# A change to a kernel

A Trainium2 kernel in raw Bass. Each change is traced through the code before it is run; then its result is given, and at the end why.

## The inputs

From the reference program:

~~~python
D_MODEL = 1024
BATCH = 1
SEQ = 1024
DEPTH = 2
GRID_W = 64
CTX_LEN = 256
F32 = jnp.float32
ALPHA = (2.0 * DEPTH) ** 0.25
BETA = (8.0 * DEPTH) ** -0.25
LN_EPS = 1e-5
NORM_EPS = 1e-6
NEG = -1e30
GLA_HEADS = 4
GLA_DK = 64
GLA_DV = 128
GLA_RANK = 16
GLA_TAU = 16.0
GLA_CHUNK = 64
NA_HEADS = 8
NA_DH = 64
NA_KH = 8
NA_KW = 16
ML_HEADS = 4
ML_DQK = 64
ML_DV = 128
ML_CHUNK = 64
SW_HEADS = 8
SW_KV_HEADS = 2
SW_DH = 64
SW_WINDOW = 128
SW_BLOCK = 128
ROPE_BASE = 10000.0
GLA_W = GLA_HEADS * GLA_DV
NA_W = NA_HEADS * NA_DH
ML_W = ML_HEADS * ML_DV
SW_W = SW_HEADS * SW_DH
EVEN_SPLITS = (GLA_HEADS * GLA_DK, GLA_HEADS * GLA_DK, GLA_W, GLA_W, 2 * GLA_RANK, NA_W, NA_W, NA_W, NA_W)
ODD_SPLITS = (ML_HEADS * ML_DQK, ML_HEADS * ML_DQK, ML_W, ML_W, 4 * ML_HEADS, SW_W, SW_KV_HEADS * SW_DH, SW_KV_HEADS * SW_DH, SW_W)
EVEN_IN = sum(EVEN_SPLITS)
ODD_IN = sum(ODD_SPLITS)
EVEN_OUT = GLA_W + NA_W
ODD_OUT = ML_W + SW_W
N_EVEN = (DEPTH + 1) // 2
N_ODD = DEPTH // 2
def setup_inputs(seed: int = 0) -> dict:
    key = jax.random.key(seed)
    ks = jax.random.split(key, 20)
    def nrm(k, shape, scale):
        return jax.random.normal(k, shape, F32) * scale
    ml_base = jnp.stack([jnp.full((ML_HEADS,), -1.0, F32), jnp.linspace(3.0, 6.0, ML_HEADS, dtype=F32)])
    return {
        'x': nrm(ks[0], (BATCH, SEQ, D_MODEL), 1.0),
        'c': nrm(ks[1], (BATCH, D_MODEL), 1.0),
        'ctx': nrm(ks[2], (BATCH, CTX_LEN, D_MODEL), 1.0),
        'c_ctx': nrm(ks[3], (D_MODEL,), 1.0),
        'w_ada': nrm(ks[4], (DEPTH, D_MODEL, 3 * D_MODEL), 0.5 * D_MODEL ** -0.5),
        'b_ada': nrm(ks[5], (DEPTH, 3 * D_MODEL), 0.02),
        'ln_g': 1.0 + nrm(ks[6], (DEPTH, D_MODEL), 0.02),
        'ln_b': nrm(ks[7], (DEPTH, D_MODEL), 0.02),
        'w_in_even': nrm(ks[8], (N_EVEN, D_MODEL, EVEN_IN), D_MODEL ** -0.5),
        'w_out_even': nrm(ks[9], (N_EVEN, EVEN_OUT, D_MODEL), BETA * EVEN_OUT ** -0.5),
        'gla_gate_w': nrm(ks[10], (N_EVEN, 2, GLA_RANK, GLA_HEADS * GLA_DK), GLA_RANK ** -0.5),
        'gla_gate_b': 2.0 + nrm(ks[11], (N_EVEN, 2, GLA_HEADS * GLA_DK), 0.1),
        'gla_norm_g': 1.0 + nrm(ks[12], (N_EVEN, GLA_W), 0.02),
        'na_rpb': nrm(ks[13], (N_EVEN, NA_HEADS, 2 * NA_KH - 1, 2 * NA_KW - 1), 0.1),
        'w_in_odd': nrm(ks[14], (N_ODD, D_MODEL, ODD_IN), D_MODEL ** -0.5),
        'w_out_odd': nrm(ks[15], (N_ODD, ODD_OUT, D_MODEL), BETA * ODD_OUT ** -0.5),
        'ml_gate_b': ml_base[None, None] + nrm(ks[16], (N_ODD, 2, 2, ML_HEADS), 0.1),
        'ml_norm_g': 1.0 + nrm(ks[17], (N_ODD, ML_W), 0.02),
        'sw_sink': nrm(ks[18], (N_ODD, SW_HEADS), 0.5),
    }
def setup_inputs(seed=0):
    import zlib
    import numpy as np
    out = dict(_drawn_inputs(seed))
    spreads = {}
    factors = {'ctx': 3.936,
     'c_ctx': 3.433,
     'b_ada': 6.716,
     'gla_gate_w': 4.282,
     'gla_gate_b': 8.0,
     'gla_norm_g': 38.57,
     'na_rpb': 64.0,
     'ml_norm_g': 60.042,
     'sw_sink': 64.0}
    for name, (base, spread) in spreads.items():
        noise = np.random.default_rng([zlib.crc32(name.encode()), seed]).standard_normal(out[name].shape)
        drawn = base * np.exp(spread * noise) if base else spread * noise
        out[name] = jnp.asarray(drawn.astype(out[name].dtype))
    for name, factor in factors.items():
        out[name] = (out[name] * factor).astype(out[name].dtype)
    return out
~~~

## The kernel

This version passes the check below. Parts that the changes do not touch are left out, as marked.

~~~python
from collections import namedtuple
from contextlib import ExitStack
import numpy as np
import concourse.bass as bass
from concourse import mybir
ALU = mybir.AluOpType
ACT = mybir.ActivationFunctionType
AX_X = mybir.AxisListType.X
F32 = mybir.dt.float32
P = 128
D = 1024
KT = D // P
LAT = 1024
CTX = 256
T = CTX + LAT
NT = T // P
# ... lines 17 to 22 left out
CHUNK = 64
GRID_W = 64
ROWS = LAT // GRID_W
DH = 64
QSCALE = DH ** -0.5
# ... lines 28 to 44 left out
VG = 8 * 3 + CT
GATE_ROWS = 64
WBUFS = 5
CHUNKS_ALL = [(0, CTX), (CTX, 512), (CTX + 512, 512)]
CHUNKS_LAT = CHUNKS_ALL[1:]
# ... lines 50 to 55 left out
CONST_W = _off
# ... lines 57 to 104 left out
    out, done, other = [], 0, 0
# ... lines 106 to 130 left out
    slots, passed, done, out = sum(s[0] != "softmax" for s in main), 0, 0, []
# ... lines 132 to 138 left out
def project(kind, dest, chunks):
    out = []
    for t0, n in chunks:
        bank, stage = Slot(), Slot()
        out += [("mm", kind, dest, t0, n, bank, stage, part) for part in range(4)]
        if dest in ("rq", "kk") and t0 >= CTX:
            out.append(("rope", kind, dest, t0, n, Slot(), stage))
    if dest == "v":
        out += [("vgather", kind[1], g, Slot()) for g in range(-(-VG // 4))]
    return out
# ... lines 149 to 151 left out
def values(group, j):
    return project((group, j, "v0"), "vt", [(t0, 2 * P) for t0 in range(0, T, 2 * P)])
# ... lines 154 to 161 left out
        turns = [("ptrans", *named(x), g) for g in range(len(turn_groups(named(x)[1])))] if 0 <= x < n else []
# ... lines 163 to 171 left out
    out, at = [], 0
    for j in range(4):
        last = j == 3
# ... lines 175 to 177 left out
        at = to
# ... lines 179 to 212 left out
def ada(l, tiles):
    out = []
    for x in range(0, len(tiles), 4):
        fs = tuple(tiles[x:x + 4])
# ... lines 217 to 225 left out
def norm(l, ci):
# ... lines 227 to 230 left out
    for f in range(KT + 1):
        if f < KT:
            out.append(("scale", l, ci, f))
        if f and l == 0:
            out.append(("next", ci, f - 1))
    return out
def qkv(group, j, chunks_q=CHUNKS_ALL):
    out = []
    for w in ("q", "k", "v") if group == "na" else ("q", "k"):
        out += project((group, j, w), w, chunks_q if w == "q" else CHUNKS_ALL)
    return out if group == "na" else out + values(group, j)
def between(products, extra):
    ends = [i + 1 for i, s in enumerate(products)
            if s[0] != "mm" and (i + 1 == len(products) or products[i + 1][0] == "mm")
            or s[0] == "mm" and s[7] == 3 and (i + 1 == len(products) or products[i + 1][0] == "mm")]
    out, at, used = [], 0, 0
    for n, e in enumerate(ends):
        out += products[at:e]
        at = e
        while used < (n + 1) * len(extra) // len(ends):
            out.append(extra[used])
# ... lines 252 to 264 stand in the diff
    fills = [between(qkv("na", j + 1), ada(1, range(8 * j, 8 * j + 8))) for j in range(3)] + [sum(gates[9:18], [])]
    s += attention(0, fills, [sum(gates[3 * j:3 * j + 3], []) for j in range(3)])
    s += sum(gates[18:], [])
    s += out_projection(0, 0, CHUNKS_ALL[:2])
    rest = out_projection(0, 1, CHUNKS_ALL[2:])
    s += rest[:7] + [("column_sum", 0, 0), ("column_sum", 0, 1)] + interleave(norm(0, 0) + norm(0, 1), rest[7:])
    ready, rest = [], []
    for kind, dest, chunks in ((("gates",), "gates", CHUNKS_ALL), (("ml", 0, "q"), "q", CHUNKS_LAT),
                               (("ml", 0, "k"), "k", CHUNKS_ALL)):
        ready += project(kind, dest, chunks[:-1])
        rest += project(kind, dest, chunks[-1:])
        if dest == "gates":
            rest.append(("rows",))
    s += ready[:8] + [("column_sum", 0, 2)] + interleave(norm(0, 2), ready[8:]) + rest
    s += values("ml", 0)
    s += [("rows_exp",)]
    s += [("rows_turn", t, Slot()) for t in range(NT)]
    fill = project(("ml", 1, "q"), "q", CHUNKS_LAT) + project(("ml", 1, "k"), "k", CHUNKS_ALL)
    fill += values("ml", 1)
# ... lines 284 to 295 left out
    for st in s:
# ... lines 297 to 304 left out
        at = {"mm": 5, "rope": 5, "ada": 3, "ada_turn": 3, "lin_turn": 2, "rows_turn": 2, "vgather": 3}.get(st[0])
        if at is not None and st[at] is not None:
            fresh = st[at] not in banks
            st[at] = banks.setdefault(st[at], len(banks))
            if fresh:
                u = st[at]
                b = 0 if single is not None else 1 - max(newest, key=lambda k: BANK_TURN[k]) if newest else 0
                BANK_OF[u], FORMER[u] = b, newest.get(b)
                newest[b], BANK_TURN[b] = u, u
        if st[0] in ("mm", "rope"):
            staged = st[2] == "gate" or (st[2] in ("rq", "kk") and st[3] >= CTX)
            st[6] = stages.setdefault(st[6], len(stages)) if staged else None
        out.append(tuple(st))
# ... lines 318 to 327 stand in the diff
RESID = [s for s in SCHEDULE if s[0] == "mm" and s[2] == "out" and s[7] == 0]
RESID_AT = {(s[1][1], s[1][2], s[3]): i for i, s in enumerate(RESID)}
STAGED = {s[6]: s for s in SCHEDULE if s[0] == "mm" and s[7] == 0 and s[6] is not None}
def pair_slot(kind):
    order = [("gla", 0), ("gla", 1), ("na", 0), ("na", 1), ("na", 2), ("na", 3), ("ml", 0), ("ml", 1),
             ("sw", 0), ("sw", 1), ("sw", 2), ("sw", 3)]
    n = order.index(kind[:2])
    return n % 2, (order[n - 2] if n >= 2 else None)
def readers(pair):
    if pair[0] in ("gla", "ml"):
        return [("lin_pe", pair[0] == "ml", pair[1]), ("lin_dve", pair[0] == "ml", pair[1])]
    return [("att_pe", int(pair[0] == "sw"), pair[1])]
def before(uid, n=1):
# ... lines 341 to 343 left out
def turn_banks():
    out, newest = {}, {}
    for s in SCHEDULE:
        if s[0] == "ptrans":
# ... lines 348 to 351 left out
def turned_by(uid, hh):
    return max(g for g, group in enumerate(turn_groups(unit_of(uid))) for item in group if item and item[0] == hh)
class Counts:
    def __init__(self, known, sems):
        self.known, self.sems, self.now, self.new = known, sems, {}, {}
    def up(self, name, *keys, by=1):
        self.now[name] = self.now.get(name, 0) + by
        for key in keys:
            assert key not in self.new, key
            self.new[key] = (name, self.now[name])
        return self.sems[name], by
    def at(self, key):
        name, value = self.known[key] if self.known is not None else ("vector_done", 1)
# ... lines 365 to 371 stand in the diff
    with ExitStack() as stack:
        def sb(name, shape):
            return stack.enter_context(nc.sbuf_tensor(name, shape, F32))
        def bank(name, n=1):
            return stack.enter_context(nc.psum_tensor(name, [P, n * 512], F32))
        sems = {n: stack.enter_context(nc.semaphore(n)) for n in SEMS}
        c = Counts(known, sems)
        at, up = c.at, c.up
        hT = sb("hT", [P, KT, T])
        yT = sb("yT", [P, KT, T])
        weights = sb("weights", [P, WBUFS, KT, P])
        pair = sb("pair", [P, 2, 2 * T + VG * P])
        kvT = sb("kvT", [P, T])
        kvV = sb("kvV", [P, NT, P])
        consts = sb("consts", [P, CONST_W])
        tables = sb("tables", [P, max(TABLES_W, 2 * BIAS)])
        cols = sb("cols", [P, COLS_W])
        mods = sb("mods", [P, 2, 24, 2])
        vstage = sb("vstage", [P, 2, 512])
        work = sb("work", [P, 4100 + 2 * T + P + 512])
        gate_w = sb("gate_w", [P, 512])
# ... lines 393 to 397 left out
        SC = bank("scores", 2)
# ... lines 399 to 401 left out
        TP = [turned[:, 0:512], turned[:, 512:1024]]
        OV = mixed[:, 0:512]
        MI = mixed[:, 512:1024]
        PJ = [bank("proj0"), mixed[:, 1024:1536]]
# ... lines 406 to 412 left out
        def pq(slot):
            return pair[:, slot, 0:T]
        def pk(slot):
# ... lines 416 to 475 left out
        def lin(at, n=2):
# ... lines 477 to 507 left out
        state = [work[:, 26 * P + d * VW:26 * P + (d + 1) * VW] for d in range(2)]
        osum = [work[:, 26 * P + 2 * VW:26 * P + 2 * VW + 512], work[:, 6788:7300]]
        x_stage = [work[:, 0:512], work[:, 512:1024]]
        sq_stage = [work[:, 1024:1536], work[:, 1536:2048]]
        mean_neg, rstd = work[:, 2048:2560], work[:, 2560:3072]
        def two(ap):
            return ap.rearrange("p (h n) -> p h n", h=2)
        def y_tiles(q):
            lo, hi = q["t"]
            y = yT[:, 2 * q["p"]:2 * q["p"] + 2, :].rearrange("p h (t n) -> p h t n", n=P)
            return y[:, :, lo:hi + 1:hi - lo, :]
        def chunk_no(t0):
            return [x[0] for x in CHUNKS_ALL].index(t0)
        def sum_bank(t0):
            return [SC[:, 0:512], SC[:, 512:1024], TP[0][:, :]][chunk_no(t0)]
# ... lines 523 to 533 stand in the diff
            return order[n - 1] if n else None
        def total(t0, n):
            return kvV[:, :, :].rearrange("p t n -> p (t n)")[:, t0:t0 + n]
        def tail(l, ci):
            return (l, ci) == (1, 2)
        def square_bank(ci):
            return [MI, OV, TP[1]][ci]
        def step_before(q, first=0, by=1):
            n = q["p"] * (NT - first) + q["i"] - first - by
            return None if n < 0 else (q["l"], n // (NT - first), n % (NT - first) + first)
        def first_wanted(l):
            return CT if l else 0
        block = stack.enter_context(nc.Block())
        @block.sync
        def _(sp):
            for name, dst, src in (("cols", cols[:, :], a["cols"]), ("ident", consts[:, 0:P], a["consts"][:, 0:P])):
                sp.dma_start(dst, src).then_inc(*up(f"{name}_loaded", ("loaded", name), by=16))
            sent = [0, 0]
            def load_weights(upto):
                while sent[0] < min(upto, len(PLAN)):
                    n = sent[0]
                    if n >= WBUFS:
                        sp.wait_ge(*at(("weight_used", n - WBUFS)))
                    sp.dma_start(weights[:, n % WBUFS, :, :], a["weights"][n]).then_inc(
                        *up(f"weight_loaded{n % WBUFS}", ("weight", n), by=16))
                    sent[0] += 1
            def load_bias(j, hh):
                if j >= 1:
                    sp.wait_ge(*at(("softmax_dve", ("att", 0, j - 1, 7))))
                sp.dma_start(tables[:, hh * BIAS:(hh + 1) * BIAS], a["bias"][2 * j + hh]).then_inc(
                    *up(f"bias_loaded{hh}", ("bias", j, hh), by=16))
# ... lines 565 to 584 stand in the diff
                        if i >= 2:
                            sp.wait_ge(*at(("resid_used", i - 2)))
                        if f == 0 and t0 == (CTX if l else 0):
                            sp.wait_ge(*at(("att_pe", l, 3)))
                            sp.wait_ge(*at(("y_turned", l, 7)))
                            if l:
                                for ci in range(1, 3):
                                    sp.wait_ge(*at(("spill", ci)))
                        src = a["x1T"] if l else a["xT"]
                        sp.dma_start(x_stage[i % 2][:, 0:n], src[f, :, t0:t0 + n]).then_inc(
                            *up(f"residual_loaded{i % 2}", ("resid", i), by=16))
                        sent[1] += 1
                    if s[2] != "lr":
                        load_weights(WEIGHT_AT[s[1]] + WBUFS)
# ... lines 599 to 602 left out
                if s[0] == "centre" and s[1:] == (0, 0, 0):
                    sp.wait_ge(*at(("softmax_dve", ("att", 0, 3, 7))))
                    sp.dma_start(tables[:, 0:TABLES_W], a["tables"]).then_inc(*up("tables_loaded", ("tables",), by=16))
            for ci in range(3):
                sp.wait_ge(*at(("spill", ci)))
            sp.wait_ge(*at(("stored", 1)))
            sp.wait_ge(*at(("stored", 2)))
        @block.tensor
        def _(pe):
            def done(ins, *keys):
                ins.then_inc(*up("tensor_done", *keys))
# ... lines 614 to 636 stand in the diff
                pe.wait_ge(*at(("total", l, KT - 1, t0)))
                done(nc.tensor.matmul(sum_bank(t0)[:, 0:n], const("ones"), total(t0, n), start=True, stop=True,
                                      skip_group_check=True), ("sum", l, t0))
            def s_mm(kind, dest, t0, n, u, stage, part):
                w = WEIGHT_AT.get(kind)
                src = yT if dest == "out" else hT
                if part == 0:
                    pe.wait_ge(*at(("lr_loaded",) if dest == "lr" else ("weight", w)))
                    wait_bank(pe, u)
                    if dest == "vt":
                        pe.wait_ge(*at(("weight", w + 1)))
                    if dest == "gates":
                        pe.wait_ge(*at(("h1", chunk_no(t0))))
                    if dest == "out" and kind[2] == 0:
                        for f in range(KT):
                            early = early_gate(kind[1], f)
                            pe.wait_ge(*at(("y_turned", kind[1], f) if early else ("gated", kind[1], f, t0)))
                if dest in ("vt", "vv"):
                    runs = [(x, k) for x in range(n // P) for k in range(KT)]
                    lo, hi = sorted((w % WBUFS, (w + 1) % WBUFS))
                    for x, k in runs[part * len(runs) // 4:(part + 1) * len(runs) // 4]:
                        tokens = hT[:, k, t0 + x * P:t0 + (x + 1) * P]
                        if dest == "vt":
                            last = nc.tensor.matmul(PJ[BANK_OF[u]][:, 2 * x * P:2 * (x + 1) * P], tokens,
                                                    weights[:, lo:hi + 1:hi - lo, k, :], start=(k == 0), stop=(k == KT - 1))
                        else:
                            last = nc.tensor.matmul(PJ[BANK_OF[u]][:, x * P:(x + 1) * P], tokens,
                                                    weights[:, w % WBUFS, k, :], start=(k == 0), stop=(k == KT - 1))
                    if part == 3:
                        used = [w, w + 1] if dest == "vt" else [w]
                        done(last, ("proj", u), *[("weight_used", x) for x in used if LAST_CHUNK[kind] == t0])
# ... lines 668 to 675 stand in the diff
                        continue
                    last = nc.tensor.matmul(PJ[BANK_OF[u]][:, 0:n], weights[:, w % WBUFS, k, :], src[:, k, t0:t0 + n],
                                            start=(k == 0), stop=(k == KT - 1))
                if part == 3:
                    done(last, ("proj", u), *([("weight_used", "lr" if dest == "lr" else w)] if LAST_CHUNK[kind] == t0 else []))
            def s_centre(l, ci, f):
                if not tail(l, ci):
                    return
                t0, n = CHUNKS_ALL[ci]
                pe.wait_ge(*at(("square", l, ci, f)))
                done(nc.tensor.matmul(square_bank(ci)[:, 0:n], const("ones"), total(t0, n) if f == 0 else
                                      sq_stage[f % 2][:, 0:n], start=(f == 0), stop=(f == KT - 1),
                                      skip_group_check=True),
                     ("square_used", l, ci, f), *([("square_sum", l, ci)] if f == KT - 1 else []))
            def s_square_sum(l, ci):
                if tail(l, ci):
                    return
                t0, n = CHUNKS_ALL[ci]
                pe.wait_ge(*at(("square_used", l, ci, KT - 1)))
                done(nc.tensor.matmul(square_bank(ci)[:, 0:n], const("ones"), total(t0, n), start=True, stop=True,
                                      skip_group_check=True), ("square_sum", l, ci))
# ... lines 697 to 701 left out
            def s_vgather(j, g, u):
# ... lines 703 to 705 left out
                for x in range(4 * g, min(4 * g + 4, VG)):
                    tokens = value_tokens(x)
                    w = tokens.free_size()
                    last = nc.tensor.transpose(PJ[BANK_OF[u]][0:w, x % 4 * P:(x % 4 + 1) * P], tokens, ident)
                done(last, ("proj", u), *([("v_gathered", j)] if 4 * g + 4 >= VG else []))
            def s_scores(uid, unit):
                _, l, j, i = uid
                if i == 0:
                    for w in (("rq",) if l else ("q", "k", "v")):
                        pe.wait_ge(*at(("filled", "sw" if l else "na", j, w)))
                    if l:
                        pe.wait_ge(*at(("filled", "sw", 0, "kk")))
                        pe.wait_ge(*at(("filled", "sw", 0, "vv")))
# ... lines 719 to 727 left out
                for part in ("ctx", "lat") if unit.ctx_first else ("lat", "ctx"):
                    if part == "lat" and not unit.nk:
                        continue
                    for hh in range(2):
                        rows = slice(hh * DH, (hh + 1) * DH)
                        q = unit_queries(pq(att_slot(l, j))[rows, :], unit)
                        keys = kvT[rows, :] if l else pk(att_slot(l, j))[rows, :]
                        to = score_bank[hh]
                        if part == "lat":
                            last = nc.tensor.matmul(to[:, lat_lo:lat_lo + unit.nk], q, unit_keys(keys, unit),
                                                    start=True, stop=True)
                        else:
                            last = nc.tensor.matmul(to[:, ctx_lo:ctx_lo + CTX], q, keys[:, 0:CTX],
                                                    start=True, stop=True)
                done(last, ("scores", uid))
            def s_ptrans(uid, unit, g):
# ... lines 744 to 747 left out
                for x, item in enumerate(group):
                    to = TP[g % 2][:, x * P:(x + 1) * P]
                    if item is None:
                        pe.wait_ge(*at(("sums_wide", uid)))
                        last = nc.tensor.transpose(to, sums_wide[uid[3] % 2], ident)
# ... lines 753 to 755 left out
                    last = nc.tensor.transpose(to[0:w, :], prob[uid[3] % 2][hh][:, o:o + w], ident)
                done(last, ("turned", uid, g))
            def s_pv(uid, unit):
# ... lines 759 to 764 left out
                nch = len(unit.chunks)
                for x, (o, w, place) in enumerate(unit.chunks):
                    for hh in range(2):
                        rows, at_col = slice(hh * DH, (hh + 1) * DH), (hh * nch + x) * P
                        last = nc.tensor.matmul(OV[rows, 0:P], vals[0:w, place, rows],
                                                prob_t[i % 2][0:w, at_col:at_col + P], start=(x == 0),
                                                stop=(x == nch - 1))
                done(last, ("pv", uid), *([("att_pe", l, j)] if i == N_UNITS[l] - 1 else []))
            def s_gate0(t):
# ... lines 774 to 779 stand in the diff
                                      start=True, stop=True), ("gate", t))
            def s_lin_scale(q):
                l, p, i = q["l"], q["p"], q["i"]
                if i == 0:
                    for w in ("q", "k", "v0"):
                        pe.wait_ge(*at(("filled", "ml" if l else "gla", p, w)))
                    if l:
                        pe.wait_ge(*at(("rows_turned", NT - 1)))
                        pe.wait_ge(*at(("tables",)))
                    else:
                        pe.wait_ge(*at(("g", NT - 1)))
# ... lines 791 to 821 left out
                for x in range(2):
                    last = turn_keys(x, OV[:, x * P:(x + 1) * P])
                done(last, ("scale", l, p, i))
            def s_lin_attend(q):
# ... lines 826 to 829 left out
                for x, t in enumerate(q["t"]):
                    for half in range(2):
                        a, b = x * P + half * CHUNK, t * P + half * CHUNK
                        for h in range(2):
                            r = slice(h * DH, (h + 1) * DH)
                            if l:
                                keys, queries = (ap(lin_slot(l, p))[r, b:b + CHUNK] for ap in (pk, pq))
                            else:
                                keys, queries = (ap[r, a:a + CHUNK] for ap in (kin, buf(q, "qin")))
                            last = nc.tensor.matmul((OV, MI)[h][half * CHUNK:(half + 1) * CHUNK,
                                                                    256 + x * CHUNK:256 + (x + 1) * CHUNK],
                                                    keys, queries, start=True, stop=True)
                done(last, ("attend", l, p, i))
            def s_lin_inside(q):
# ... lines 844 to 848 left out
                for h in range(2):
                    for x, t in enumerate(q["t"]):
                        o = (2 * h + x) * CHUNK
                        for half in range(2):
                            r = slice(half * CHUNK, (half + 1) * CHUNK)
                            last = nc.tensor.matmul(out_of(l, h, x)[r, :], buf(q, "at")[r, o:o + CHUNK],
# ... lines 855 to 857 left out
            def s_lin_chunk(q, n):
# ... lines 859 to 867 left out
                if q["wanted"]:
# ... lines 869 to 872 left out
                    for x, d in enumerate(q["d"]):
                        half = n if d == 0 else 1 - n
                        o = x * P + half * CHUNK
                        for h in range(2):
                            r = slice(h * DH, (h + 1) * DH)
                            last = nc.tensor.matmul(out_of(l, h, x)[half * CHUNK:(half + 1) * CHUNK, :],
# ... lines 879 to 883 left out
                for x, (d, t) in enumerate(zip(q["d"], q["t"])):
                    half = n if d == 0 else 1 - n
                    r = slice(half * CHUNK, (half + 1) * CHUNK)
                    for h in range(2):
                        o = x * P + h * DH
                        last = nc.tensor.matmul(TP[half][h * DH:(h + 1) * DH, P:P + vw], buf(q, "kd")[r, o:o + DH],
                                                pv(slot)[r, t, h, 0:vw], start=True, stop=True)
                done(last, ("update", l, p, i, n))
            def s_lin_turn(q, u):
# ... lines 893 to 895 left out
                for x in range(4):
                    xs = slice(x * P, (x + 1) * P)
                    last = nc.tensor.transpose(PJ[BANK_OF[u]][:, xs], osum[i % 2][:, xs], ident)
                done(last, ("proj", u), ("osum_used", l, p, i))
            def s_rows_turn(t, u):
                if t == 0:
                    pe.wait_ge(*at(("rows_act",)))
                    pe.wait_ge(*at(("rows_dve",)))
                wait_bank(pe, u)
                for i, k in enumerate((0, 6, 7)):
                    last = nc.tensor.transpose(PJ[BANK_OF[u]][:, i * GATE_ROWS:(i + 1) * GATE_ROWS],
# ... lines 907 to 913 stand in the diff
                    "lin_inside": s_lin_inside, "lin_chunk": s_lin_chunk, "lin_turn": s_lin_turn, "rows_turn": s_rows_turn,
                    "column_sum": s_column_sum, "centre": s_centre, "square_sum": s_square_sum}
            for s in SCHEDULE:
                if s[0] in part:
                    part[s[0]](*s[1:])
        @block.vector
        def _(dve):
            V = nc.vector
            def link(ins, *keys):
                ins.then_inc(*up("vector_done", *keys))
                dve.wait_ge(*c.last("vector_done"))
            def s_setup():
# ... lines 926 to 935 left out
            def s_ada(l, fs, u):
                dve.wait_ge(*at(("ada", l, fs[0])))
                if ada_before(l, fs):
                    dve.wait_ge(*at(("ada_turn", *ada_before(l, fs))))
                link(V.tensor_copy(ada_rows, ada_bank(fs, u)), ("rows_copied", l, fs[0]),
                     *([("proj_free", u)] if u is not None else []))
            def s_ada_turn(l, fs, u):
                dve.wait_ge(*at(("ada_turn", l, fs[0])))
# ... lines 944 to 956 left out
            def s_mm(kind, dest, t0, n, u, stage, part):
# ... lines 958 to 960 left out
                if dest == "vv":
                    dve.wait_ge(*at(("proj", u)))
                    dve.wait_ge(*at(("sum", 0, CTX + 512)))
# ... lines 964 to 1105 left out
                link(V.tensor_tensor(two(buf(q, "at")), of_two(2), other, ALU.mult),
                     ("attend_done", l, p, i))
# ... lines 1108 to 1159 left out
            def s_rows():
# ... lines 1161 to 1177 left out
                first, then = slice(CTX - 1, None, -1), slice(T - 1, CTX - 1, -1)
# ... lines 1179 to 1218 left out
            def s_next(ci, f):
# ... lines 1220 to 1222 left out
                link(V.tensor_scalar(hT[:, f, t0:t0 + n], yT[:, f, t0:t0 + n], mods[:, 1, 8 + f, w:w + 1],
                                     mods[:, 1, f, w:w + 1], ALU.mult, ALU.add),
                     *([("h1", ci)] if f == KT - 1 else []))
            part = {"setup": s_setup, "ada": s_ada, "ada_turn": s_ada_turn,
                    "modulate": s_modulate, "mm": s_mm,
                    "rope": s_rope, "vgather": s_vgather, "softmax": s_softmax, "ptrans": s_ptrans, "pv": s_pv,
                    "gate0": s_gate0, "lin_scale": s_lin_scale, "lin_mul": s_lin_mul,
                    "lin_attend": s_lin_attend, "lin_chunk": s_lin_chunk, "lin_out": s_lin_out, "lin_norm": s_lin_norm, "rows": s_rows,
                    "centre": s_centre, "square_sum": s_square_sum, "scale": s_scale, "next": s_next}
            for s in SCHEDULE:
                if s[0] in part:
                    part[s[0]](*s[1:])
        @block.scalar
        def _(act):
            def link(ins, *keys):
                ins.then_inc(*up("scalar_done", *keys))
                act.wait_ge(*c.last("scalar_done"))
            def run(out, in_, func, keys=(), **kw):
                link(nc.scalar.activation(out, in_, func, **kw), *keys)
            def s_setup():
# ... lines 1243 to 1248 stand in the diff
                ps = PJ[BANK_OF[u]][:, 0:n]
                if dest == "out":
                    i = RESID_AT[(kind[1], kind[2], t0)]
                    act.wait_ge(*at(("resid", i)))
                    run(x_stage[i % 2][:, 0:n], x_stage[i % 2][:, 0:n], ACT.Copy, [("resid_scaled", i)], scale=ALPHA)
                    return
                if dest == "vv" or dest == "vt" and kind[0] == "gla":
                    return
                act.wait_ge(*at(("proj", u)))
                if dest == "vt":
# ... lines 1259 to 1261 left out
                    run(value_tiles(kind, t0), two_tiles(u), ACT.Copy,
                        [("proj_free", u)] + ([("filled", *kind)] if t0 + n == T else []))
                    return
                if stage is not None:
                    if stage >= 2:
                        act.wait_ge(*at(("stage_used", stage - 2)))
                    else:
                        act.wait_ge(*at(("weight_used", "lr")))
# ... lines 1270 to 1274 left out
                    else:
                        run(st, ps, ACT.Copy, [("staged", stage), ("proj_free", u)],
                            scale=QSCALE if dest == "rq" else 1.0)
# ... lines 1278 to 1281 left out
                elif dest == "gates":
                    act.wait_ge(*at(("spill", chunk_no(t0))))
# ... lines 1284 to 1288 left out
                elif dest == "v":
# ... lines 1290 to 1295 left out
                    for c, (c0, nc_) in enumerate(KEY_COLS):
                        last = c == 3
# ... lines 1298 to 1303 left out
                else:
# ... lines 1305 to 1307 left out
                    dst = (pq if dest == "q" else pk)(slot)[:, t0:t0 + n]
                    if kind[0] == "na" and dest == "q" and t0 >= CTX:
                        dst, ps = by_box(pq(slot), t0, n, True), by_box(ps, 0, n, False)
                    scaled = dest == ("k" if kind[0] == "ml" else "q")
                    run(dst, ps, ACT.Copy, [("proj_free", u)] + ([("filled", *kind)] if t0 + n == T else []),
                        scale=QSCALE if scaled else 1.0)
# ... lines 1314 to 1339 left out
            def s_lin_scale(q):
                l, p, i = q["l"], q["p"], q["i"]
                act.wait_ge(*at(("scale", l, p, i)))
# ... lines 1343 to 1345 left out
                elif p:
                    for d in range(2):
                        act.wait_ge(*at(("state", l, 0, NT - 1, 0, d)))
# ... lines 1349 to 1370 left out
            def s_lin_turn(q, u):
                l, p, i = q["l"], q["p"], q["i"]
                act.wait_ge(*at(("proj", u)))
                for h in range(2):
                    f = 2 * p + h
                    keys = []
                    if h:
                        keys = [("proj_free", u)]
# ... lines 1379 to 1392 left out
            def s_rows_turn(t, u):
                act.wait_ge(*at(("proj", u)))
                src = PJ[BANK_OF[u]][:, 0:3 * GATE_ROWS].rearrange("p (i g r) -> p i g r", i=3, g=2)[:, :, :, 0:4]
# ... lines 1396 to 1398 left out
            def s_centre(l, ci, f):
                t0, n = CHUNKS_ALL[ci]
# ... lines 1401 to 1403 left out
                run(sq_stage[f % 2][:, 0:n] if f else total(t0, n), hT[:, f, t0:t0 + n], ACT.Square, [("square", l, ci, f)])
            def s_rstd(l, ci):
                n = CHUNKS_ALL[ci][1]
                act.wait_ge(*at(("square_sum", l, ci)))
                run(rstd[:, 0:n], square_bank(ci)[:, 0:n], ACT.Ln, scale=1.0 / D, bias=col("eps", 0))
                run(rstd[:, 0:n], rstd[:, 0:n], ACT.Exp, [("rstd", l, ci)], scale=-0.5)
            def s_scale(l, ci, f):
                t0, n = CHUNKS_ALL[ci]
                act.wait_ge(*at(("scaled", l, ci, f)))
                run(yT[:, f, t0:t0 + n], hT[:, f, t0:t0 + n], ACT.Identity, [("x_after", l, ci, f)],
                    scale=col("ln_g", l * 8 + f), bias=col("ln_b", l * 8 + f))
                if f % 2:
                    dst, lo = (a["out"], t0 - CTX) if l else (a["x1T"], t0)
                    act.dma_start(dst[f - 1:f + 1, :, lo:lo + n].rearrange("k p n -> p k n"),
# ... lines 1418 to 1424 stand in the diff
            for s in SCHEDULE:
                if s[0] in part:
                    part[s[0]](*s[1:])
        @block.gpsimd
        def _(pool):
            def s_mm(kind, dest, t0, n, u, stage, part):
                if dest != "out" or part != 3:
                    return
# ... lines 1433 to 1438 left out
                pool.tensor_tensor(total(t0, n), hT[:, 0, t0:t0 + n] if f == 1 else total(t0, n), hT[:, f, t0:t0 + n],
                                   ALU.add).then_inc(*up("pool_done", ("total", l, f, t0)))
            def s_ptrans(uid, unit, g):
                if uid[1] and g == len(turn_groups(unit)) - 1:
# ... lines 1443 to 1448 left out
                    pool.tensor_tensor(sums, sums, unit_tokens(yT[:, 4 + j, :], unit), ALU.mult).then_inc(
# ... lines 1450 to 1459 left out
            part = {"mm": s_mm, "ptrans": s_ptrans}
# ... lines 1461 to 1508 left out
def weight_tiles(w):
# ... lines 1510 to 1517 left out
    def columns(kind):
        k = kind[0]
        if k == "ada":
            return wa[kind[1]][:, kind[2] * P:(kind[2] + 1) * P]
        if k == "lr":
            return spread(we, [(0, 1536), (16, 1552)], 16)
        if k == "gates":
            return spread(wod, [(0, 1536), (64, 1540), (32, 1544), (96, 1548)], 4)
        if k in ("gla", "ml"):
            src, p = (we if k == "gla" else wod), kind[1]
            o = {"q": p * P, "k": 256 + p * P, "v0": 512 + 256 * p, "v1": 640 + 256 * p}[kind[2]]
            return src[:, o:o + P]
        if k == "na":
            o = {"q": 1568, "k": 2080, "v": 2592}[kind[2]] + kind[1] * P
            return we[:, o:o + P]
        if k == "sw":
            if kind[2] == "q":
                return wod[:, 1552 + order[kind[1] * P:(kind[1] + 1) * P]]
            o = {"k": 2064, "v": 2192}[kind[2]]
            return wod[:, o:o + P]
        if k == "gate":
            l, f = kind[1], kind[2]
            if f < 4:
                return (wod if l else we)[:, 1024 + f * P:1024 + (f + 1) * P]
            if l == 0:
                return we[:, 3104 + (f - 4) * P:3104 + (f - 3) * P]
# ... lines 1544 to 1550 stand in the diff
        (kr0, nr), (kc0, nc) = KEY_ROWS[r], KEY_COLS[c]
        q_r, q_c = np.divmod(np.arange(P), BOX_C)
        q_r, q_c = (q_r + r * BOX_R)[:, None], (q_c + c * BOX_C)[:, None]
        k_r, k_c = np.divmod(np.arange(nr * nc), nc)
        k_r, k_c = (k_r + kr0)[None], (k_c + kc0)[None]
        r_lo, c_lo = np.clip(q_r - 4, 0, ROWS - 8), np.clip(q_c - 8, 0, GRID_W - 16)
        ok = (k_r >= r_lo) & (k_r < r_lo + 8) & (k_c >= c_lo) & (k_c < c_lo + 16)
        d_r, d_c = np.clip(k_r - q_r + 7, 0, 14), np.clip(k_c - q_c + 15, 0, 30)
        lo = o + (CTX if r else 0)
        out[:, :, lo:lo + nr * nc] = np.where(ok[None], rpb[:, d_r, d_c], np.float32(NEG))
    return out
def layouts(w):
    cols = np.zeros((P, COLS_W), np.float32)
# ... lines 1564 to 1566 left out
    put("b_ada", w["b_ada"].reshape(2 * 24, P).T)
    put("ln_g", w["ln_g"].reshape(2 * KT, P).T)
# ... lines 1569 to 1580 left out
    gate_w = np.zeros((P, 512), np.float32)
# ... lines 1582 to 1586 left out
    weights, lr_w = weight_tiles(w)
    return {"consts": constants(), "cols": cols, "gate_w": gate_w, "tables": layer1_tables(),
            "bias": bias_tables(w["na_rpb"][0]), "weights": weights, "lr_w": lr_w, "xT": np.ascontiguousarray(xT)}
def declare(nc, arrays):
    a = {n: nc.dram_tensor(f"in_{n}", v.shape, F32, kind="ExternalInput").ap() for n, v in arrays.items()}
    a["x1T"] = nc.dram_tensor("x1T", (KT, P, T), F32, kind="Internal").ap()
# ... lines 1593 to 1605 left out
~~~

## The check

Each version is built for the chip and then run in the instruction-level simulator with its race detector on. The run must end, and the outputs must be finite and agree with the reference within bounds. A version can fail by a data race, a semaphore race, a deadlock, NaN or inf, wrong values, a read of memory that it has not written, or a refusal by the build. The simulator fills memory that was never written with NaN and refuses most reads of bytes that still belong to an earlier tile.

## Change 1, to the kernel above

~~~diff
--- before.py
+++ after.py
@@ -252,13 +252,14 @@
             used += 1
     return out
 def make_schedule():
-    s, early = [("setup",)], project(("lr",), "lr", CHUNKS_ALL)
+    s, depth = [("setup",)], 0
     for x in range(0, KT, 2):
         s += [("ada", 0, ada_first(x), None), ("ada_turn", 0, ada_first(x), None), ("modulate", x), ("modulate", x + 1)]
-        if x:
-            s += [early[x // 2 - 1], early[4 + x // 2 - 1]]
-    s += [early[3], early[7]]
-    s += early[8:] + between(qkv("gla", 0), [("gate0", t) for t in range(NT)])
+        while depth < (x + 1 if x + 2 < KT else KT):
+            s.append(("early", depth))
+            depth += 1
+    s += [("early_copy",)] + project(("lr",), "lr", CHUNKS_ALL)
+    s += between(values("gla", 0), [("gate0", t) for t in range(NT)])
     s += interleave(scan(0, 0), qkv("gla", 1))
     s += interleave(scan(0, 1), between(qkv("na", 0), ada(0, range(16, 24))))
     gates = [project(("gate", 0, f), "gate", [c]) for f in range(8) for c in CHUNKS_ALL]
@@ -318,10 +319,11 @@
     return out
 BANK_OF, FORMER, BANK_TURN, BEFORE_ATT = {}, {}, {0: -1, 1: -2}, {}
 SCHEDULE = make_schedule()
-PLAN = []
+FIRST = [("ada", 0, _f) for _s in SCHEDULE if _s[0] == "ada" and _s[3] is None for _f in _s[2]]
+PLAN = [("gla", 0, "q"), ("gla", 0, "k")]
 for _s in SCHEDULE:
     for _k in [("ada", _s[1], _f) for _f in _s[2]] if _s[0] == "ada" else [_s[1]] if _s[0] == "mm" else []:
-        if _k != ("lr",) and _k not in PLAN:
+        if _k not in FIRST and _k != ("lr",) and _k not in PLAN:
             PLAN += [_k, (*_k[:2], "v1")] if _k[2:] == ("v0",) else [_k]
 WEIGHT_AT = {k: n for n, k in enumerate(PLAN)}
 LAST_CHUNK = {s[1]: s[3] for s in SCHEDULE if s[0] == "mm"}
@@ -365,7 +367,7 @@
         return self.sems[name], value
     def last(self, name):
         return self.sems[name], self.now[name]
-SEMS = (["pool_done", "tensor_done", "vector_done", "scalar_done", "constants_loaded", "cols_loaded", "ident_loaded", "lr_loaded", "tables_loaded",
+SEMS = (["first_loaded0", "first_loaded1", "first_loaded2", "first_loaded3", "pool_done", "tensor_done", "vector_done", "scalar_done", "constants_loaded", "cols_loaded", "ident_loaded", "lr_loaded", "tables_loaded",
          "residual_loaded0", "residual_loaded1", "bias_loaded0", "bias_loaded1"]
         + ["spilled0", "spilled1", "spilled2", "stored1", "stored2"] + [f"x_loaded{k}" for k in range(KT)] + [f"weight_loaded{i}" for i in range(WBUFS)])
 def build(nc, a, known):
@@ -523,11 +525,18 @@
         ada_rows = work[:, 6400:6400 + P]
         cond_wide = work[:, 6528:6784].rearrange("p (k n) -> p k n", n=32)
         def ada_bank(fs, u):
-            if u is None:
-                return (MI, OV, TP[0], TP[1])[fs[0] // 2][:, 0:P]
-            return PJ[BANK_OF[u]][:, 0:P]
+            return SC[:, 512:512 + P] if u is None else PJ[BANK_OF[u]][:, 0:P]
         def ada_turn_bank(fs, u):
-            return SC[:, fs[0] // 2 * P:(fs[0] // 2 + 1) * P] if u is None else PJ[BANK_OF[u]][:, 0:P]
+            return SC[:, 512 + P:512 + 2 * P] if u is None else PJ[BANK_OF[u]][:, 0:P]
+        first_at = ([yT[:, :, :].rearrange("p k t -> p (k t)")[:, x * D:(x + 1) * D] for x in range(8)]
+                    + [work[:, x * D:(x + 1) * D] for x in range(4)]
+                    + [pair[:, 1, x * D:(x + 1) * D] for x in range(4)])
+        def first_weights(n):
+            return first_at[n].rearrange("p (k n) -> p k n", k=KT)
+        def early_bank(w, t0):
+            if t0 == 0:
+                return SC[:, 0:CTX] if w == "q" else SC[:, CTX:2 * CTX]
+            return ((MI, OV) if w == "q" else TP)[chunk_no(t0) - 1][:, :]
         def ada_before(l, fs):
             order = [(s[1], s[2][0]) for s in SCHEDULE if s[0] == "ada"]
             n = order.index((l, fs[0]))
@@ -565,20 +574,22 @@
             def load_x(k):
                 if k < KT:
                     sp.dma_start(hT[:, k, :], a["xT"][k]).then_inc(*up(f"x_loaded{k}", ("x", k), by=16))
+            for g in range(4):
+                for n in range(4 * g, 4 * g + 4):
+                    sp.dma_start(first_weights(n), a["weights"][len(PLAN) + n]).then_inc(
+                        *up(f"first_loaded{g}", *([("first", g)] if n % 4 == 3 else []), by=16))
+                load_x(2 * g)
+                load_x(2 * g + 1)
+                if g == 0:
+                    load_weights(2)
+            sp.dma_start(vstage[:, 0, 0:256], a["lr_w"]).then_inc(*up("lr_loaded", ("lr_loaded",), by=16))
+            for name, dst, src in (("gate_w", gate_w[:, :], a["gate_w"]),
+                                   ("consts", consts[:, P:CONST_W], a["consts"][:, P:CONST_W])):
+                sp.dma_start(dst, src).then_inc(*up("constants_loaded", ("loaded", name), by=16))
             load_weights(WBUFS)
-            load_x(0)
-            load_x(1)
-            sp.dma_start(vstage[:, 0, 0:256], a["lr_w"]).then_inc(*up("lr_loaded", ("lr_loaded",), by=16))
             for s in SCHEDULE:
-                if s[0] == "ada":
+                if s[0] == "ada" and s[3] is not None:
                     load_weights(WEIGHT_AT[("ada", s[1], s[2][0])] + WBUFS)
-                    if s[3] is None:
-                        load_x(s[2][1] + 1)
-                        load_x(s[2][1] + 2)
-                    if s[3] is None and s[2][1] == KT - 1:
-                        for name, dst, src in (("gate_w", gate_w[:, :], a["gate_w"]),
-                                               ("consts", consts[:, P:CONST_W], a["consts"][:, P:CONST_W])):
-                            sp.dma_start(dst, src).then_inc(*up("constants_loaded", ("loaded", name), by=16))
                 if s[0] == "mm" and s[7] == 0:
                     if s[2] == "out":
                         l, f, t0, n, i = s[1][1], s[1][2], s[3], s[4], sent[1]
@@ -614,23 +625,40 @@
             def s_setup():
                 pe.wait_ge(*at(("cond",)))
             def s_ada(l, fs, u):
-                ns = [WEIGHT_AT[("ada", l, f)] for f in fs]
-                for n in ns:
-                    pe.wait_ge(*at(("weight", n)))
-                if u is not None:
+                if u is None:
+                    tiles_of = [first_weights(FIRST.index(("ada", l, f))) for f in fs]
+                    pe.wait_ge(*at(("first", fs[0] // 2)))
+                    if ada_before(l, fs):
+                        pe.wait_ge(*at(("mods", *ada_before(l, fs))))
+                    used = []
+                else:
+                    ns = [WEIGHT_AT[("ada", l, f)] for f in fs]
+                    tiles_of = [weights[:, n % WBUFS, :, :] for n in ns]
+                    for n in ns:
+                        pe.wait_ge(*at(("weight", n)))
                     wait_bank(pe, u)
+                    used = [("weight_used", n) for n in ns]
                 for k in range(KT):
-                    for g, n in enumerate(ns):
+                    for g, tile in enumerate(tiles_of):
                         last = nc.tensor.matmul(ada_bank(fs, u)[32 * g:32 * (g + 1), :], cond_wide[:, k, :],
-                                                weights[:, n % WBUFS, k, :], start=(k == 0), stop=(k == KT - 1))
-                done(last, ("ada", l, fs[0]), *[("weight_used", n) for n in ns])
+                                                tile[:, k, :], start=(k == 0), stop=(k == KT - 1))
+                done(last, ("ada", l, fs[0]), *used)
+            def s_early(k):
+                pe.wait_ge(*at(("modulated", k)))
+                for n, w in enumerate(("q", "k")):
+                    if k == 0:
+                        pe.wait_ge(*at(("weight", n)))
+                    for t0, m in CHUNKS_ALL:
+                        last = nc.tensor.matmul(early_bank(w, t0), weights[:, n, k, :], hT[:, k, t0:t0 + m],
+                                                start=(k == 0 and (w == "q" or t0 > 0)), stop=(k == KT - 1),
+                                                skip_group_check=True)
+                    if k == KT - 1:
+                        done(last, ("early", w), ("weight_used", n))
             def s_ada_turn(l, fs, u):
                 pe.wait_ge(*at(("loaded", "ident")))
                 pe.wait_ge(*at(("rows_copied", l, fs[0])))
                 if u is not None:
                     wait_bank(pe, u)
-                elif fs[0]:
-                    pe.wait_ge(*at(("mods", l, fs[0] - 2)))
                 done(nc.tensor.transpose(ada_turn_bank(fs, u), ada_rows, ident), ("ada_turn", l, fs[0]))
             def s_column_sum(l, ci):
                 t0, n = CHUNKS_ALL[ci]
@@ -668,8 +696,7 @@
                     return
                 for k in range(2 * part, 2 * part + 2):
                     if dest == "lr":
-                        if t0 <= CTX:
-                            pe.wait_ge(*at(("modulated", k)))
+                        pe.wait_ge(*at(("modulated", k)))
                         rows = slice(32 * (k % 3), 32 * (k % 3 + 1))
                         last = nc.tensor.matmul(PJ[BANK_OF[u]][rows, 0:n], vstage[:, 0, 32 * k:32 * (k + 1)],
                                                 src[:, k, t0:t0 + n], start=(k < 3), stop=(k >= KT - 3))
@@ -774,6 +801,8 @@
                 if t == 0:
                     pe.wait_ge(*at(("filled_lr",)))
                     pe.wait_ge(*at(("loaded", "consts")))
+                    for w in ("q", "k"):
+                        pe.wait_ge(*at(("filled", "gla", 0, w)))
                 if t >= 2:
                     pe.wait_ge(*at(("g", t - 2)))
                 done(nc.tensor.matmul(SC[:, t % 2 * 512:t % 2 * 512 + 512], kvT[0:97, t * P:(t + 1) * P], gate_w[0:97, :],
@@ -907,7 +936,7 @@
                                                yT[0:GATE_ROWS, k, t * P:(t + 1) * P],
                                                ident[0:GATE_ROWS, 0:GATE_ROWS])
                 done(last, ("proj", u))
-            part = {"setup": s_setup, "ada": s_ada, "ada_turn": s_ada_turn,
+            part = {"setup": s_setup, "ada": s_ada, "ada_turn": s_ada_turn, "early": s_early,
                     "mm": s_mm, "rope": s_rope, "vgather": s_vgather, "scores": s_scores,
                     "ptrans": s_ptrans, "pv": s_pv, "gate0": s_gate0,
                     "lin_scale": s_lin_scale, "lin_attend": s_lin_attend,
@@ -1243,6 +1272,12 @@
                 nc.scalar.preload_act_table_set("natural_log_exp_and_others")
                 act.wait_ge(*at(("loaded", "cols")))
                 run(rstat[:, :], col("cond", 0, 16), ACT.Exp, [("cond_exp",)], scale=-1.0)
+            def s_early_copy():
+                for w in ("q", "k"):
+                    act.wait_ge(*at(("early", w)))
+                    for t0, n in CHUNKS_ALL:
+                        run((pq if w == "q" else pk)(0)[:, t0:t0 + n], early_bank(w, t0), ACT.Copy,
+                            [("filled", "gla", 0, w)] if t0 + n == T else [], scale=QSCALE if w == "q" else 1.0)
             def s_mm(kind, dest, t0, n, u, stage, part):
                 if part != 3:
                     return
@@ -1418,7 +1453,7 @@
                                   yT[:, f - 1:f + 1, t0:t0 + n]).then_inc(
                         *up(f"stored{ci}" if l else f"spilled{ci}",
                             *([("stored" if l else "spill", ci)] if f == KT - 1 else []), by=16))
-            part = {"setup": s_setup, "mm": s_mm, "softmax": s_softmax, "ptrans": s_ptrans,
+            part = {"setup": s_setup, "early_copy": s_early_copy, "mm": s_mm, "softmax": s_softmax, "ptrans": s_ptrans,
                     "gate0": s_gate0, "lin_scale": s_lin_scale, "lin_square": s_lin_square, "lin_turn": s_lin_turn,
                     "rows": s_rows, "rows_exp": s_rows_exp, "rows_turn": s_rows_turn,
                     "centre": s_centre, "rstd": s_rstd, "scale": s_scale}
@@ -1544,7 +1579,7 @@
             return wod[:, 2320 + order[(f - 4) * P:(f - 3) * P]]
         return (wo_o if kind[1] else wo_e)[:, kind[2] * P:(kind[2] + 1) * P]
     lr = columns(("lr",))[:, 0:32].reshape(KT, P, 32).transpose(1, 0, 2).reshape(P, KT * 32)
-    return np.stack([columns(k).reshape(KT, P, P).transpose(1, 0, 2) for k in PLAN]), np.ascontiguousarray(lr)
+    return np.stack([columns(k).reshape(KT, P, P).transpose(1, 0, 2) for k in PLAN + FIRST]), np.ascontiguousarray(lr)
 def bias_tables(rpb):
     out = np.zeros((8, P, BIAS), np.float32)
     for (r, c), o in BIAS_OF.items():
~~~

### Trace

1. The hunks, in order.
- `make_schedule`: the interleaved `lr` steps leave. `("early", depth)` steps and `("early_copy",)` arrive, `lr` runs afterwards, and `values("gla", 0)` replaces `qkv("gla", 0)`.
- `FIRST` lists the 16 bankless ada tiles. `PLAN` starts with gla q and k.
- `SEMS` gains `first_loaded0..3`.
- `ada_bank` and `ada_turn_bank` for `u is None` move to `SC[:, 512:640]` and `SC[:, 640:768]`. `first_at` places tiles in `yT`, `work` and `pair[:, 1]`. `early_bank` uses SC, MI, OV and TP.
- Sync queue: the first weights, all of x, `lr_w`, `gate_w` and `consts` load up front.
- PE: `s_ada` is split and `s_early` is new. `s_ada_turn` loses its `mods` wait.
- The `lr` matmul waits on `modulated` for every chunk.
- `s_gate0` waits on `filled` q and k.
- The part tables gain `early` and `early_copy`. ACT gains `s_early_copy`.
- `weight_tiles` stacks `PLAN + FIRST`.

2. Schedule by hand. x=0 gives limit 1, so early 0. x=2 gives limit 3, so early 1 and 2. x=4 gives early 3 and 4. At x=6, `x + 2 < KT` is false, so early 5, 6 and 7 follow. Every `early k` stands after `modulate k`. The body of `ada_first` is left out. The old line `load_x(s[2][1] + 1)` and the test `s[2][1] == KT - 1` give `fs[0] = x` and `fs[1] = x + 1`. Four tiles per step fill the four 32-row groups, which makes 16 tiles for 16 `first_at` entries.

3. Can `first_loaded{g}` be met early? Four DMAs add 16 each. The key `("first", g)` is recorded on the fourth, at 64. PE waits `at(("first", fs[0] // 2))`, which is 64, the full total, and nothing else increments that semaphore. `constants_loaded` carries the same two DMAs as before. `load_weights(2)` and then `load_weights(WBUFS)` send tiles 0..4 without waits, one per semaphore.

4. Weights ring and deadlock. Tile 5 waits `("weight_used", 0)`, raised by `s_early(7)`, which needs `modulated 7`, x tiles 0..7 and weight 0. All of those DMAs are issued before the first wait of the schedule loop. `WEIGHT_AT` is looked up for ada only when `s[3] is not None`, so the missing FIRST keys are never read. `a["weights"][len(PLAN) + n]` matches the stacking order. No cycle forms here.

5. Written-bits of the shared bank `SC[:, 0:512]`. At k=0, q with t0=0 starts and writes columns 0:256. By the Trainium skill, PSUM — Partial Sum Buffer, a starting matmul clears the bits of its whole bank on the quadrants it writes, and a later one without start overwrites where the bit is clear. The k matmul at t0=0 has `start` false and overwrites 256:512, then accumulates from k=1. The other four chunks have a bank each (MI, OV, TP[0], TP[1]) and start at k=0. The ada matmuls start in `SC[:, 512:640]`, the second bank, so the open groups keep their bits.

6. Ada bank reuse. `s_ada(x)` on PE writes bank 1 after `("mods", *ada_before)`. DVE copied `ada_bank` before its `ada_turn` work, and `link` waits after each instruction. The transpose into 640:768 waits `rows_copied`. Since `s_ada` now waits on the previous `mods`, the wait removed from `s_ada_turn` is covered by PE program order. The line that raises `mods` is left out.

7. Are the `first_at` regions overwritten too soon?
- `work[:, 0:4096]` ends below `ada_rows` at 6400 and `cond_wide` at 6528.
- `yT` flat 0:8192 lies inside 10240.
- `pair[:, 1, 0:4096]` needs `2 * T + VG * P`, which is 2560 + (24 + CT)·128 ≥ 5632.

Each region is written by its DMA before the `first` wait and last read by `s_ada` at x=2, 4 and 6. The ACT write of gla 1 into slot 1 waits `("proj", u)`, a later PE count. Several writers of `work` at setup are left out.

8. `s_early_copy`, with the counts. At k=7 PE issues, in order:
- the q matmuls into `SC[:, 0:256]`, MI and OV, with `done(last, ("early", "q"), ...)` on the OV matmul;
- then the k matmuls into `SC[:, 256:512]`, TP[0] and TP[1], with `("early", "k")` on the last.

No wait stands between the two groups, because `("weight", n)` is awaited only at k=0. ACT runs `act.wait_ge(*at(("early", w)))` for q, and its first instruction reads `early_bank("q", 0)`, which is `SC[:, 0:CTX]`.

9. Is that read ordered against the PE write of `SC[:, 256:512]`? `("early", "q")` is raised before the k matmul at t0=0 is issued. ACT waits for `("early", "k")` only after its three q copies. PE waits for nothing from ACT here. Columns 0:256 and 256:512 are bytes 0..1023 and 1024..2047 of one 2 KiB bank, on all 128 partitions. The same skill page states that two engines on one bank and quadrant collide even at disjoint columns, TensorE write against ScalarE read included, and that PSUM must be guarded by bank, not by address. The matmul that follows the increment and the copy released by it become ready at the same moment. No printed line orders them, so this is a PSUM bank conflict. `skip_group_check=True` is an argument of the matmul and adds no wait.

10. The remaining reads of the copy. The q copy from MI follows its writer. PE then runs `lr` into `PJ[0]` and `PJ[1] = mixed[:, 1024:1536]`, which are separate banks from OV and MI. The k copies follow `("early", "k")`, which is the last early write. `s_gate0` overwrites both SC banks only after `filled` q and k, and at t=0 that wait precedes every later use of MI, OV and TP on PE.

11. Legality. Each early output is at most 512 fp32 columns within one bank. The moving slice has `m` equal to the bank width: 256 for t0=0, otherwise 512. ACT reads PSUM and writes `pair` in SBUF. The keys `("filled", "gla", 0, w)` and `("weight_used", 0/1)` are raised once, because the old `project` steps for them are gone. `pair_slot(("gla", 0))` is slot 0, matching `pq(0)`. QSCALE goes on q, as in `s_mm`. No SBUF or PSUM tensor is added.

12. Weighing. Semaphores, the weight ring, written-bits and shapes close. The one open finding is step 9: ACT's read of `SC[:, 0:256]` after `("early", "q")` is unordered against PE's last accumulation into `SC[:, 256:512]` in the same bank. The missing order holds on every schedule and arises early, before gate0. The values themselves look right, so a pass would need the detector to compare bytes only. The forecast is a data race in the form of a PSUM bank conflict.

Verdict before the run: it fails with a data race (chance of passing: 24 in 100).

### Result

The version failed with a data race.

~~~text
PsumBankConflict: PSUM bank conflict (core 0): Activation READ(scores) and the earlier PE WRITE(scores) both use PSUM bank 0, partitions 0-31, and nothing orders them: the earlier instruction is PE instruction #178 and engine Activation is only synchronized with PE instructions through #177.
Prior Instruction I-616 :  PE Matmult out=[dt.float32@scores_set+256:[[1024, 128], [1, 256]]] in=[dt.float32@hT_set+8960:[[10240, 128], [1, 256]], dt.float32@weights_set+1920:[[5120, 128], [1, 128]]] start_tensor_calc=False stop_tensor_calc=True tile_size=(128, 128) tile_position=(0, 0) 
Current Instruction I-12076 : ACT Activation wait:S[tensor_done]>=9 out=[dt.float32@pair_set:[[11776, 128], [1, 256]]] in=[dt.float32@scores_set:[[1024, 128], [1, 256]], 0, 0.125, 0] func=ActivationFunctionType.Copy  update:S[scalar_done]++1
~~~

## Trying a fix

Step 9 found this fault. The message's wait `tensor_done>=9` is `("early", "q")` and reaches PE #177; #178 is the `k` matmul writing `scores_set+256` while ACT reads `scores_set`. ACT must wait for `("early", "k")` first, which keeps PE's order and the shared bank.

~~~diff
--- before.py
+++ after.py
@@ -1275,5 +1275,5 @@
             def s_early_copy():
                 for w in ("q", "k"):
-                    act.wait_ge(*at(("early", w)))
+                    act.wait_ge(*at(("early", "k")))
                     for t0, n in CHUNKS_ALL:
                         run((pq if w == "q" else pk)(0)[:, t0:t0 + n], early_bank(w, t0), ACT.Copy,
~~~

The `("early", "k")` increment follows every early matmul on PE, so all six copies then read finished banks. PE reaches it without waiting for ACT's copies, so no cycle arises. `s_gate0` still waits for both `filled` keys before it writes SC. The remaining risk is a later fault that the first one hid, most likely where loads into `yT`, `work` or `pair` meet left-out lines. Chance of passing: 86 in 100.

The patched version passed the check.

The pass confirms that the wait for `("early", "k")` closes the bank conflict and that the forecast's feared later fault did not show in the simulator; the patched version was not run on a chip. It cures the fault but orders more than needed: the q copies from MI and OV give up their overlap with the last k matmuls. Only the q copy at t0=0 needs the later wait. ACT runs its copies in order and this one comes first, so to keep the overlap the copies from MI and OV would have to go ahead of it behind `("early", "q")`, with the `filled` key of q raised on the copy that then comes last.

## Why change 1 failed

The rule that decides the case comes from the Trainium skill, PSUM — Partial Sum Buffer: two engines must not use one bank and quadrant at once, even at different addresses. Before the change, q and k went chunk by chunk through `PJ[BANK_OF[u]]`, and ACT's copy waited for `("proj", u)`, raised on the last matmul of that chunk.

A chip could be harmed too: by that page, where the two accesses overlap in time, this raises `PSUM_COLLISION` and colliding reads mostly return wrong data (not run on a chip).

The trace in hindsight. Step 9 decided it, on the order laid out in step 8, and the message names the same pair of accesses. Its timing is not exact: the increment of `("early", "q")` fires when the last q matmul completes, and PE may have issued the k matmul by then. The finding stands, because the wait does not count the k matmul. The result settles the doubt of step 12: the detector compares banks, not bytes only. Step 2 rested on the left-out `ada_first`, step 6 on the left-out line that raises `mods`, and step 7 on left-out writers of `work`; the patched version changes none of these, and its pass settles them for the simulator. The `pair_set` row of 11776 gives a slot of 5888, within step 7's bound of at least 5632.

To carry over. When two matmul outputs are packed into one PSUM bank, check that each ScalarE or VectorE access of either part is ordered against every matmul into the same quadrants of that bank, not only against the writer of its own columns. Either the access waits for the matmul, or the matmul waits for the access.
